# A change to a kernel

A Trainium2 kernel in Tile. Each change is traced through the code before it is run; then its result is given, and at the end why.

## The inputs

From the reference program:

~~~python
D_MODEL = 1024
BATCH = 1
SEQ = 256
DEPTH = 2
MIX_WIDTH = D_MODEL
SGU_CHUNK = 128
SGU_WIDTH = MIX_WIDTH // 2
SGU_GROUPS = 4
SGU_GROUP_DIM = SGU_WIDTH // SGU_GROUPS
ATT_WIDTH = MIX_WIDTH - SGU_WIDTH
ATT_HEAD_DIM = 64
ATT_HEADS = ATT_WIDTH // ATT_HEAD_DIM
IDX_HEADS = 4
IDX_HEAD_DIM = 64
TOPK_MAX = 256
ROPE_THETA = 500000.0
ROPE_FRACTION = 4
D_FF = 2816
Q_BLOCK = 128
RMS_EPS = 1e-6
N_MOD = 9
OFF_SGU_U = 0
OFF_SGU_V = OFF_SGU_U + SGU_WIDTH
OFF_Q = OFF_SGU_V + SGU_WIDTH
OFF_K = OFF_Q + ATT_WIDTH
OFF_V = OFF_K + ATT_WIDTH
OFF_IQ = OFF_V + ATT_WIDTH
OFF_IK = OFF_IQ + IDX_HEADS * IDX_HEAD_DIM
OFF_IW = OFF_IK + IDX_HEAD_DIM
PROJ_WIDTH = OFF_IW + IDX_HEADS
GRID_W = 64
CTX_LEN = 256
N_MIXERS = 2
N_ATTN_LAYERS = (DEPTH + N_MIXERS - 1) // N_MIXERS
N_LRU_LAYERS = DEPTH // N_MIXERS
HEAD_DIM = 64
N_HEADS = D_MODEL // HEAD_DIM
N_KV_HEADS = 4
GQA_GROUP = N_HEADS // N_KV_HEADS
WINDOW = 128
BLOCK = 128
ROPE_BASE = 10000.0
D_RNN = 1280
CONV_W = 4
def setup_inputs(seed=0):
    out = dict(first_inputs(seed))
    for name, value in second_inputs(seed + 1).items():
        if name != "x":
            out[name + "_2"] = value
    return out
def setup_inputs(seed=0):
    import zlib
    import numpy as np
    out = dict(_drawn_inputs(seed))
    spreads = {}
    factors = {'ada_b': 3.473,
     'norm_ffn1': 8.0,
     'norm_mix': 5.043,
     'sgu_b': 8.0,
     'norm_ffn2': 8.0,
     'final_norm': 8.068,
     'attn_sink_2': 64.0,
     'lru_conv_b_2': 18.49,
     'lru_b_a_2': 200.0,
     'lru_b_i_2': 200.0,
     'ada_b_2': 6.196,
     'norm_g_2': 3.566,
     'lru_w_a_2': 6.678,
     'lru_w_i_2': 3.135}
    for name, (base, spread) in spreads.items():
        noise = np.random.default_rng([zlib.crc32(name.encode()), seed]).standard_normal(out[name].shape)
        drawn = base * np.exp(spread * noise) if base else spread * noise
        out[name] = __import__('jax').numpy.asarray(drawn.astype(out[name].dtype))
    for name, factor in factors.items():
        out[name] = (out[name] * factor).astype(out[name].dtype)
    return out
~~~

## The kernel

This version passes the check below. Parts that the changes do not touch are left out, as marked.

~~~python
from contextlib import ExitStack
import numpy as np
import concourse.bass as bass
import concourse.tile as tile
from concourse import mybir
from concourse._compat import with_exitstack
F = mybir.dt.float32
FR = mybir.dt.float32r
I32 = mybir.dt.int32
AF = mybir.ActivationFunctionType
OP = mybir.AluOpType
AX = mybir.AxisListType
D = 1024
S = 256
KT = D // 128
DFF = 2816
DFF2 = 4096
DRNN = 1280
# ... lines 19 to 22 left out
C_ID, C_LOW, C_UP, C_INV, C_ROPE = 0, 128, 256, 384, 392
C_W = 648
def constants():
# ... lines 26 to 30 left out
    inv = (10000.0 ** (-np.arange(0, 32, 2) / 32)).astype(np.float32)
    n = np.arange(S)
    ar = (n // 64).astype(np.float32)[:, None] * inv
    ac = (n % 64).astype(np.float32)[:, None] * inv
# ... lines 35 to 37 left out
    sin = (np.sin(ang) * sign).reshape(2, 128, 64).transpose(1, 0, 2)
    c[:, C_ROPE:C_ROPE + 128] = cos.reshape(128, 128)
    c[:, C_ROPE + 128:] = sin.reshape(128, 128)
    c[:, C_INV:C_INV + 8] = (500000.0 ** (-np.arange(0, 16, 2) / 16)).astype(np.float32)
    return c
class Step:
# ... lines 44 to 51 stand in the diff
    n = int(np.prod(dims))
    v = t[:, :n]
    if len(dims) == 1:
        return v
    if len(dims) == 2:
# ... lines 57 to 63 stand in the diff
        pool = lambda name, bufs, **k: ctx.enter_context(tc.tile_pool(name=name, bufs=bufs, **k))
        self.p_const = pool("const", 1)
        self.p_raw = pool("raw", self.RAW)
        self.p_hi = pool("whi", self.HI)
        self.p_lo = pool("wlo", self.HI)
        self.p_g = pool("g", 26)
        self.p_h = pool("h", 12)
        self.p_sm = pool("sm", 6)
        self.p_ps = pool("ps", 8, space=bass.MemoryType.PSUM)
        self.uid = 0
        self.steps = []
# ... lines 75 to 77 left out
    def const(self, n, name, dt=F):
        return self.p_const.tile([128, n], dt, name=name, tag=name)
    def g(self, dt=F):
        return self.p_g.tile([128, 1024], dt, name=self.name("g"), tag="g")
    def h(self, dt=F):
        return self.p_h.tile([128, 512], dt, name=self.name("h"), tag="h")
    def sm(self):
        return self.p_sm.tile([128, 32], F, name=self.name("s"), tag="s")
    def ps(self):
        return self.p_ps.tile([128, 512], F, name=self.name("ps"), tag="ps")
    def st(self, out, fn, chunks=(), pe=0.0, needs=(), gives=(), glue=False):
        out.append(Step(fn, list(chunks), pe, list(needs), list(gives), glue))
    def load(self, ch):
        nc = self.nc
        if ch.pre is not None:
            ch.pre()
        ch.raw = self.p_raw.tile([128, 1024], F, name=self.name("raw"), tag="raw")
        v = shaped(ch.raw, ch.dims)
# ... lines 96 to 102 stand in the diff
        lo = self.p_lo.tile([128, 1024], FR, name=self.name("wl"), tag="wl")
        n = ch.n
        nc.scalar.copy(out=hi[:, :n], in_=ch.raw[:, :n])
        nc.vector.tensor_tensor(out=lo[:, :n], in0=ch.raw[:, :n], in1=hi[:, :n].bitcast(F), op=OP.subtract)
        ch.hi, ch.lo = shaped(hi, ch.dims), shaped(lo, ch.dims)
# ... lines 108 to 138 stand in the diff
            return main
        total = sum(s.pe for s in main) or 1.0
        out, j, t = [], 0, 0.0
        for s in main:
            out.append(s)
            t += s.pe
            while j < len(aux) and (j + 1) * total <= t * len(aux) * 1.0001:
                out.append(aux[j])
# ... lines 147 to 149 left out
    def merge(main, fill, plan):
# ... lines 151 to 153 left out
        tm, tf = sum(s.pe for s in main), sum(s.pe for s in fill) or 1.0
# ... lines 155 to 157 left out
        while i < len(main) or j < len(fill):
            rm = ready(main[i]) if i < len(main) else float("inf")
            rf = ready(fill[j]) if j < len(fill) else float("inf")
            if i < len(main) and main[i].pe == 0 and rm < float("inf"):
                take = main
            elif j < len(fill) and fill[j].pe == 0 and rf < float("inf"):
                take = fill
            elif i < len(main) and main[i].glue:
                take = main
            elif j < len(fill) and fill[j].glue:
                take = fill
            elif rm <= t and not (rf <= t and df / tf < plan(dm / tm)):
                take = main
            elif rf <= t or rf < rm:
                take = fill
            else:
                take = main
            if take is main:
                s, r, i = main[i], rm, i + 1
# ... lines 177 to 180 left out
            assert r < float("inf"), (s.needs, i, j)
# ... lines 182 to 188 left out
            out.append(s)
        return out
    def put_split(self, hi, lo, src):
        self.nc.scalar.copy(out=hi, in_=src)
        self.nc.vector.tensor_tensor(out=lo, in0=src, in1=hi.bitcast(F), op=OP.subtract)
    def rstd(self, ss, n=1):
        nc = self.nc
        r = self.sm()
        nc.vector.tensor_scalar(out=r[:, :n], in0=ss, scalar1=1.0 / D, scalar2=EPS, op0=OP.mult, op1=OP.add)
        nc.gpsimd.tensor_tensor(out=r[:, 8:8 + n], in0=r[:, :n], in1=self.mhalf[:, :n], op=OP.pow)
        return r[:, 8:8 + n]
    def mm3(self, out, wh, wl, xh, xl, first, last):
        mm = self.nc.tensor.matmul
        mm(out, wh, xh, start=first, stop=False)
        mm(out, wh, xl, start=False, stop=False)
        mm(out, wl, xh, start=False, stop=last)
    def setup(self):
# ... lines 206 to 225 stand in the diff
        nc.vector.memset(one[:, :128], 1.0)
        self.ones = self.const(128, "ones", FR)
        nc.vector.tensor_copy(out=self.ones, in_=one[:, :128])
        self.ccol = self.const(24, "ccol")
# ... lines 230 to 236 stand in the diff
        nc.vector.tensor_copy(out=pf[:, :2], in_=pos)
# ... lines 238 to 244 stand in the diff
        c2 = float(np.float32(np.floor((two_pi - c1) * 2 ** 21) / 2 ** 21))
        c3 = float(np.float32(two_pi - c1 - c2))
        for out, quarter in ((self.rsin, 0.0), (self.rcos, 0.25)):
            k, r = self.sm(), self.sm()
            kk, rr = k[:, :16], r[:, :16]
            nc.vector.tensor_scalar(out=kk, in0=an[:, :16], scalar1=float(1.0 / two_pi), scalar2=quarter,
                                    op0=OP.mult, op1=OP.add)
            nc.vector.tensor_scalar(out=kk, in0=kk, scalar1=magic, scalar2=None, op0=OP.add)
            nc.vector.tensor_scalar(out=kk, in0=kk, scalar1=magic, scalar2=None, op0=OP.subtract)
            src = an[:, :16]
            for cpart in (c1, c2, c3):
                nc.vector.scalar_tensor_tensor(out=rr, in0=kk, scalar=-cpart, in1=src, op0=OP.mult, op1=OP.add)
                src = rr
            if quarter:
                nc.vector.tensor_scalar(out=rr, in0=rr, scalar1=float(np.pi / 2), scalar2=None, op0=OP.add)
# ... lines 260 to 273 stand in the diff
        nc.tensor.transpose(p[:, :110], rows[:110, :128], self.ident[:110, :110])
        nc.vector.tensor_copy(out=self.lv, in_=p[:, :110])
        lam = self.lv[:, 90:110]
        a, e, y, q = self.sm()[:, :20], self.sm()[:, :20], self.sm()[:, :20], self.sm()[:, :20]
        nc.vector.tensor_scalar(out=a, in0=lam, scalar1=-1.0, scalar2=None, op0=OP.mult)
        nc.vector.tensor_tensor(out=e, in0=lam, in1=a, op=OP.min)
        nc.scalar.activation(out=e, in_=e, func=AF.Exp)
        nc.vector.tensor_scalar(out=y, in0=e, scalar1=2.0, scalar2=None, op0=OP.add)
# ... lines 282 to 285 left out
        for n in range(17, 0, -2):
            nc.vector.tensor_tensor(out=q, in0=q, in1=e, op=OP.mult)
            nc.vector.tensor_scalar(out=q, in0=q, scalar1=2.0 / n, scalar2=None, op0=OP.add)
        nc.vector.tensor_tensor(out=q, in0=q, in1=y, op=OP.mult)
        nc.vector.scalar_tensor_tensor(out=q, in0=a, scalar=0.0, in1=q, op0=OP.max, op1=OP.add)
# ... lines 291 to 299 stand in the diff
        return g
    def ada(self, w, b, j, c0, kind, dst, gain=None):
        nc, out = self.nc, []
        st = {}
        col = slice(j * D, (j + 1) * D)
        def pre():
            st["acc"] = self.g()
# ... lines 307 to 318 stand in the diff
            if gain is not None:
                st["gain"] = self.bcast_row(gain)
        self.st(out, parts, gives=[((id(dst), 0), 3.0)])
        def fin():
            hi, lo = st["hi"], st["lo"]
            d = self.g()
            for c in range(2):
                p = self.ps()
                cs = slice(c * 512, (c + 1) * 512)
                nc.tensor.matmul(p, self.ones, hi[:, cs], start=True, stop=False)
                nc.tensor.matmul(p, self.ones, lo[:, cs], start=False, stop=True)
                if kind == "scale":
                    nc.vector.scalar_tensor_tensor(out=d[:, cs], in0=p, scalar=1.0, in1=st["gain"][:, cs],
                                                   op0=OP.add, op1=OP.mult)
                elif kind == "gate":
                    nc.vector.tensor_tensor(out=d[:, cs], in0=p, in1=st["gain"][:, cs], op=OP.mult)
                else:
                    nc.scalar.activation(out=d[:, cs], in_=p, func=AF.Copy, scale=0.5 if kind == "half" else 1.0)
            dst[0] = d
            st.clear()
        self.st(out, fin, pe=0.9, needs=[(id(dst), 0)], gives=[((id(dst), 1), 1.5)])
        return out
    def adas(self, *vectors):
        out, late = [], None
        for v in vectors:
            v = list(v)
            fin = v.pop()
            if late is not None:
                v.insert(2, late)
            late = fin
            out += v
        return out + [late]
    def norm(self, x, A, SH, hT, e, vec_events=False):
        nc = self.nc
        chains, trs = [], []
        for tt in range(2):
            st = {}
            def chain(tt=tt, st=st):
# ... lines 357 to 360 left out
                nc.vector.tensor_tensor(out=h, in0=h, in1=SH[0], op=OP.add)
# ... lines 362 to 364 left out
            def tr(tt=tt, st=st):
                if tt == 0:
                    hT[:] = [self.g(FR).rearrange("p (k t) -> p k t", k=4) for _ in range(4)]
                h = st.pop("h")
                for half in range(2):
                    p = self.blocks_T(h[:, half * 512:(half + 1) * 512], 4)
                    ts = slice(tt * 128, (tt + 1) * 128)
# ... lines 372 to 374 left out
            self.st(trs, tr, pe=1.0, needs=[(e, "h", tt)], gives=[((e, "T", tt), 2.2)])
        return chains + trs
    def in_mm(self, p, m, chunks, hT):
        for k in range(KT):
            ch, kk = chunks[k // 4], k % 4
            cs = slice(m * 128, (m + 1) * 128)
            self.mm3(p[:, m], ch.hi[:, kk, cs], ch.lo[:, kk, cs], hT[k // 4][:, kk], hT[2 + k // 4][:, kk],
                     k == 0, k == KT - 1)
    def in_pair(self, out, w, c0, hT, done, needs=(), gives=()):
        ch = [Chunk([(None, w[h * 512:(h + 1) * 512, c0:c0 + 256].rearrange("(k p) c -> p k c", p=128))], (4, 256))
              for h in range(2)]
        st = {}
        def a():
            st["p"] = self.ps().rearrange("p (m t) -> p m t", m=2)
            self.in_mm(st["p"], 0, ch, hT)
        def b():
            self.in_mm(st["p"], 1, ch, hT)
            for c in ch:
                c.hi = c.lo = None
            done(st.pop("p"))
        self.st(out, a, ch, 2.65, needs=needs)
        self.st(out, b, [], 2.65, gives=gives, glue=True)
# ... lines 397 to 399 left out
    def tok_chunks(self, out, w, r0, nk, c0, n, src, done, needs=(), gives=()):
        st = {}
        for q in range(nk // 2):
            rows = slice(r0 + q * 256, r0 + (q + 1) * 256)
            ch = Chunk([(None, w[rows, c0:c0 + n].rearrange("(k p) c -> p k c", p=128))], (2, n))
            def fn(q=q, ch=ch):
                if q == 0:
                    st["p"] = [self.ps(), self.ps()]
                mm = self.nc.tensor.matmul
                for kk in range(2):
                    k = q * 2 + kk
                    xh, xl = src(k)
                    for tt in range(2):
                        ts = slice(tt * 128, (tt + 1) * 128)
                        o = st["p"][tt][:, :n]
                        mm(o, xh[:, ts], ch.hi[:, kk], start=k == 0, stop=False)
                        mm(o, xh[:, ts], ch.lo[:, kk], start=False, stop=False)
                        mm(o, xl[:, ts], ch.hi[:, kk], start=False, stop=k == nk - 1)
                ch.hi = ch.lo = None
                if q == nk // 2 - 1:
                    done(st.pop("p"))
            self.st(out, fn, [ch], 2.65 * n / 512, needs=needs if q == 0 else (), gives=gives if q == nk // 2 - 1 else ())
    def out_mm(self, acc, ch, ah, al, tt, first, last):
        mm = self.nc.tensor.matmul
        ts = slice(tt * 128, (tt + 1) * 128)
        for c in range(2):
            cs = slice(c * 512, (c + 1) * 512)
            o = acc[2 * tt + c]
            mm(o, ah[:, ts], ch.hi[:, cs], start=first, stop=False)
            mm(o, ah[:, ts], ch.lo[:, cs], start=False, stop=False)
        for c in range(2):
            cs = slice(c * 512, (c + 1) * 512)
            mm(acc[2 * tt + c], al[:, ts], ch.hi[:, cs], start=False, stop=last)
    def out_steps(self, w, order, act, e, finish, gives, tail=4):
        per, acc = [], []
        nk = len(order)
        chs = {k: Chunk([(None, w[k * 128:(k + 1) * 128, :])], (D,)) for k in order}
        def use(k, tts):
            if k == order[0] and 0 in tts:
                acc[:] = [self.ps() for _ in range(4)]
            for tt in tts:
                self.out_mm(acc, chs[k], act[k][0], act[k][1], tt, k == order[0], k == order[-1])
                if k == order[-1]:
                    finish(acc, tt)
            if 1 in tts:
                chs[k].hi = chs[k].lo = act[k] = None
        for k in order[:nk - tail]:
            out = []
            self.st(out, lambda k=k: use(k, (0, 1)), [chs[k]], 2.65, needs=[(e, "a", k)])
            per.append(out)
        last = []
        for tt in range(2):
            for k in order[nk - tail:]:
                self.st(last, lambda tt=tt, k=k: use(k, (tt,)), [chs[k]] if tt == 0 else [], 1.32,
                        needs=[(e, "a", k)], gives=[gives(tt)] if k == order[-1] else (), glue=tt + k > order[nk - tail])
        return per, last
    def add_gated(self, x, y, tt, G):
        nc = self.nc
        for c in range(2):
            cs = slice(c * 512, (c + 1) * 512)
            u = self.h()
            nc.vector.tensor_tensor(out=u, in0=y[c], in1=G[0][:, cs], op=OP.mult)
            nc.vector.tensor_tensor(out=x[:, tt, cs], in0=x[:, tt, cs], in1=u, op=OP.add)
    def add_normed(self, x, y, tt, G):
# ... lines 464 to 468 left out
        nc.vector.tensor_tensor(out=ss[:, 2:3], in0=ss[:, 0:1], in1=ss[:, 1:2], op=OP.add)
        r = self.rstd(ss[:, 2:3])
        for c in range(2):
            cs = slice(c * 512, (c + 1) * 512)
            u = self.h()
            nc.vector.scalar_tensor_tensor(out=u, in0=y[c], scalar=r, in1=G[0][:, cs], op0=OP.mult, op1=OP.mult)
            nc.vector.tensor_tensor(out=x[:, tt, cs], in0=x[:, tt, cs], in1=u, op=OP.add)
# ... lines 476 to 485 left out
        out, st = [], {}
# ... lines 487 to 520 left out
    def ctx_out(self, out, w, r0, nk, act, y, first, needs, gives):
        nc = self.nc
        def done(c):
            def fn(p):
                cs = slice(c * 512, (c + 1) * 512)
                if first and c == 0:
                    y[:] = [self.g(), self.g()]
                for tt in range(2):
                    if first:
                        nc.scalar.copy(out=y[tt][:, cs], in_=p[tt])
                    else:
                        nc.vector.tensor_tensor(out=y[tt][:, cs], in0=y[tt][:, cs], in1=p[tt], op=OP.add)
                if c == 1:
                    act[:] = [None] * nk
# ... lines 535 to 569 left out
    def mix(self, l, hT, e, finish, gives):
        nc, t = self.nc, self.t
        w = t["mix_w_in"][l]
        out, st = [], {}
        Q0, K0, V0, I0 = 1024, 1536, 2048, 2560
        tsl = [slice(0, 128), slice(128, 256)]
        def prep_sgu():
            raw = self.h().rearrange("p (g s) -> p g s", g=4)
# ... lines 578 to 722 left out
        def pv(m):
            o = self.ps()
            for j in range(3):
                for a in range(2):
                    rows = slice(a * 64, a * 64 + 64)
# ... lines 728 to 735 left out
                st["at"] = self.act_tile()
# ... lines 737 to 765 left out
        E = lambda *k: (e,) + k
        self.tok_chunks(out, w, 0, KT, I0, 324, ht, got_i, needs=hn, gives=[(E("i"), 4.5)])
        self.tok_chunks(out, w, 0, KT, K0, 512, ht, got_qk("k"), gives=[(E("kt"), 5.5)])
        self.st(out, prep_i)
        self.st(out, idx_T, pe=0.7, needs=[E("i")], gives=[(E("iT"), 1.5)])
# ... lines 771 to 775 left out
        self.st(out, k_T, pe=0.9, needs=[E("kt")])
        self.tok_chunks(out, w, 0, KT, V0, 512, ht, got_v)
        self.st(out, q_T, pe=0.9, needs=[E("qt")], gives=[(E("qT"), 1.2)])
        self.st(out, lambda: topk(0), gives=[(E("k0"), 6.0)])
        self.st(out, prep_sgu, gives=[(E("sw"), 4.0)])
        self.tok_chunks(out, w, 0, KT, 512, 512, ht, got_va)
        self.st(out, lambda: scores(1), pe=3.5, needs=[E("k1"), E("qT")], gives=[(E("P1"), 10.0)])
        self.in_pair(out, w, 0, hT, got_u(0), gives=[(E("u0"), 0.8)])
        self.st(out, lambda: scores(0), pe=1.8, needs=[E("k0")], gives=[(E("P0"), 8.0)])
        self.in_pair(out, w, 256, hT, got_u(1), gives=[(E("u1"), 0.8)])
        self.st(out, hT.clear)
        self.st(out, sgu_T, pe=0.5, needs=[E("sw")], gives=[(E("swT"), 1.0)])
# ... lines 788 to 811 left out
    def attn(self, hT, is_x, kv, e, finish, gives, y=None):
        nc, t = self.nc, self.t
        w = t["attn_w_qkv_2"][0]
        out, st = [], {}
        tsl = [slice(0, 128), slice(128, 256)]
        def got_kv(p):
            ks = []
            for _ in range(2):
# ... lines 820 to 822 left out
                ks.append(k)
            v = self.h().rearrange("p (t c) -> p t c", t=2)
            st["kd"] = []
            for tt in range(2):
# ... lines 827 to 829 left out
                if is_x:
# ... lines 831 to 834 left out
                st["kd"].append(kd)
            kv.append((ks, v))
# ... lines 837 to 844 left out
        def got_q(c):
            def got(p):
                st[f"qt{c}"] = []
                for tt in range(2):
                    q = self.h().rearrange("p (n k) -> p n k", k=64)
                    src = p[tt].rearrange("p (n k) -> p n k", k=64)
                    if is_x:
# ... lines 852 to 854 left out
                    st[f"qt{c}"].append(q)
            return got
        def q_T(c):
            q = self.g().rearrange("p (m t) -> p m t", m=4)
            for tt in range(2):
                p = self.blocks_T(st[f"qt{c}"][tt].rearrange("p n k -> p (n k)"), 4).rearrange("p (m t) -> p m t", m=4)
                nc.scalar.activation(out=q[:, :, tsl[tt]], in_=p, func=AF.Copy, scale=0.125)
            st[f"qt{c}"] = None
            st[f"q{c}"] = q
        def scores(j, tt):
            src = kv[::-1] if is_x else kv
# ... lines 866 to 869 left out
            for b in range(4 // per):
                p = self.ps().rearrange("p (h k) -> p h k", k=n)
                for i in range(per):
# ... lines 873 to 875 left out
                    for s, (ks, _) in enumerate(src):
                        nc.tensor.matmul(p[:, i, s * 256:(s + 1) * 256], q, ks[j // 2][:, j % 2, a],
                                         start=True, stop=True)
                if is_x:
                    o = p[:, 0, (1 - tt) * 128:(2 - tt) * 128]
                    nc.vector.tensor_tensor(out=o, in0=o, in1=self.up if tt else self.low, op=OP.add)
                nc.vector.tensor_reduce(out=mx[:, b * per:(b + 1) * per], in_=p, axis=AX.X, op=OP.max)
                banks.append(p)
            sk = self.sink[:, 4 * j:4 * j + 4]
            nc.vector.tensor_tensor(out=mx[:, 0:4], in0=mx[:, 0:4], in1=sk, op=OP.max)
            nc.vector.tensor_scalar(out=mx[:, 4:8], in0=mx[:, 0:4], scalar1=-1.0, scalar2=None, op0=OP.mult)
            nc.vector.tensor_tensor(out=mx[:, 8:12], in0=sk, in1=mx[:, 4:8], op=OP.add)
            nc.scalar.activation(out=mx[:, 8:12], in_=mx[:, 8:12], func=AF.Exp)
            P = []
            for i in range(4):
                if i % per == 0:
                    P.append(self.h().rearrange("p (h k) -> p h k", k=n))
                nc.scalar.activation(out=P[-1][:, i % per], in_=banks[i // per][:, i % per], func=AF.Exp,
                                     bias=mx[:, 4 + i:5 + i], accum_out=mx[:, 12 + i:13 + i])
            nc.vector.tensor_tensor(out=mx[:, 12:16], in0=mx[:, 12:16], in1=mx[:, 8:12], op=OP.add)
# ... lines 896 to 900 left out
        def p_T(j, tt):
            nk = 4 if is_x else 2
            if tt == 0:
                st[f"PT{j}"] = [(self.g() if is_x else self.h()).rearrange("p (k t) -> p k t", t=256) for _ in range(4)]
# ... lines 905 to 913 left out
        def pv(j):
            src = kv[::-1] if is_x else kv
            nk = 2 * len(src)
            ah, al = self.act_tile()
            for mm_ in range(2):
                o = self.ps()
# ... lines 920 to 927 left out
        def prep():
            tab = self.h()[:, :256]
            nc.sync.dma_start(out=tab, in_=t["cst"][:, C_ROPE:])
            st["rope"] = tab.rearrange("p (f t k) -> p f t k", f=2, t=2)
        if is_x:
# ... lines 933 to 935 left out
        E = lambda *k: (e,) + k
        z = 1.0 if is_x else 0.5
        self.tok_chunks(out, w, 0, KT, 1024, 512, ht, got_kv, needs=[E("T", 0), E("T", 1)], gives=[(E("kt"), 5.0)])
        self.tok_chunks(out, w, 0, KT, 0, 512, ht, got_q(0), gives=[(E("q0"), 5.0)])
        self.st(out, k_T, pe=0.9, needs=[E("kt")])
        self.tok_chunks(out, w, 0, KT, 512, 512, ht, got_q(1), gives=[(E("q1"), 5.0)])
        self.st(out, lambda: q_T(0), pe=0.9, needs=[E("q0")], gives=[(E("qT0"), 1.5)])
        self.st(out, hT.clear)
        self.st(out, lambda: q_T(1), pe=0.9, needs=[E("q1")], gives=[(E("qT1"), 1.5)])
        for n in range(9):
            if n < 8:
                j, tt = n // 2, n % 2
                self.st(out, lambda j=j, tt=tt: scores(j, tt), pe=3.5 * z, needs=[E(f"qT{j // 2}"), "kv"] if is_x else
                        [E(f"qT{j // 2}")], gives=[(E("P", j, tt), 7.0)])
            if n:
                j, tt = (n - 1) // 2, (n - 1) % 2
                self.st(out, lambda j=j, tt=tt: p_T(j, tt), pe=1.8 * z, needs=[E("P", j, tt)], gives=[(E("PT", j, tt), 1.5)])
                if tt:
                    self.st(out, lambda j=j: pv(j), pe=3.3 * z, needs=[E("PT", j, 0), E("PT", j, 1)],
                            gives=[(E("a", 2 * j + i), 1.5) for i in range(2)])
        def clear():
            st.clear()
            if is_x:
                kv.clear()
        self.st(out, clear, gives=[] if is_x else [("kv", 0.0)])
        if not is_x:
            self.ctx_out(out, t["attn_w_o_2"][0], 0, 8, act, y, True, [E("a", k) for k in range(8)], [((e, "y"), 1.0)])
            return out
        per, last = self.out_steps(t["attn_w_o_2"][0], list(range(8)), act, e, finish, gives)
        for s in per:
            out += s
        return out + last
    def lru(self, hT, is_x, carry, e, finish, gives):
# ... lines 969 to 984 stand in the diff
                                                       in1=u[:, m, lo:hi], op0=OP.mult, op1=OP.add)
                ux = self.g(FR).rearrange("p (s m t) -> p s m t", s=2, m=2)
# ... lines 987 to 1040 stand in the diff
                nc.scalar.activation(out=ge, in_=p, func=AF.Gelu_apprx_tanh)
                nc.vector.tensor_tensor(out=ge, in0=ge, in1=st.pop(f"y{n}"), op=OP.mult)
# ... lines 1043 to 1064 stand in the diff
            out += s
        return out + last
    def build(self, upto=99):
        nc, t = self.nc, self.t
        self.setup()
        x, c = self.xr, self.cr
        cell = lambda: [None]
        def vecs(w, b, l, j, c0, gains, kinds):
            cells = [cell(), cell(), cell()]
            steps = [self.ada(w[l], b[l], 3 * j + n, c0, kind, cl, gain)
                     for n, kind, cl, gain in zip((1, 0, 2), kinds, cells, gains)]
            return cells, steps
        xs, kv = [], []
        carry = self.const(20, "carry")
        ws, bs = t["ada_w"], t["ada_b"]
        for l in range(2):
            for j, nm in enumerate(("ffn1", "mix", "ffn2")):
                v = vecs(ws, bs, l, j, 0, (t["norm_" + nm][l], None, None),
                         ("scale", "copy", "copy" if nm == "mix" else "half"))
                xs.append((v, nm, l))
        ws, bs, ng = t["ada_w_2"], t["ada_b_2"], t["norm_g_2"]
        kinds = ("scale", "copy", "gate")
        gains = lambda l, j: (ng[l][2 * j], None, ng[l][2 * j + 1])
        for l in range(2):
            for j, nm in enumerate(("attn" if l == 0 else "lru", "mlp")):
                xs.append((vecs(ws, bs, l, j, 8, gains(l, j), kinds), nm, l))
        cs = [(vecs(ws, bs, 0, 0, 16, gains(0, 0), kinds), "attn"), (vecs(ws, bs, 0, 1, 16, gains(0, 1), kinds), "mlp"),
              (vecs(ws, bs, 1, 0, 16, gains(1, 0), kinds), "lru")]
        fill = []
        for i, ((cells, _), nm) in enumerate(cs):
# ... lines 1095 to 1097 left out
            if nm == "attn":
                fill += self.attn(hT, False, kv, e, None, None, y=y)
            elif nm == "mlp":
                fill += self.ctx_mlp(t["mlp_w1_2"][0], t["mlp_w2_2"][0], hT, y, e)
            else:
                fill += self.lru(hT, False, carry, e, None, None)
            if nm != "lru":
                def fin(y=y, G=G):
                    for tt in range(2):
                        self.add_normed(c, [y[tt][:, :512], y[tt][:, 512:]], tt, G)
                    y.clear()
                    G[0] = None
                self.st(fill, fin, needs=[(e, "y"), (id(G), 1)], gives=[((f"c{i + 1}", "x", tt), 8.0) for tt in range(2)])
# ... lines 1111 to 1119 stand in the diff
            hT, e = [], f"x{i}"
            if i == 6:
                self.st(main, self.final_norm, needs=[("x6", "y", 0), ("x6", "y", 1)],
                        gives=[(("x6", "x", tt), 5.0) for tt in range(2)])
            main += self.norm(x, A, SH, hT, e)
# ... lines 1125 to 1130 left out
            if nm == "mix":
                body = self.mix(l, hT, e, finish, gives)
            elif nm == "attn":
                body = self.attn(hT, True, kv, e, finish, gives)
            elif nm == "lru":
                body = self.lru(hT, True, carry, e, finish, gives)
            elif nm == "mlp":
                body = self.mlp(self.sqrelu_pair, t["mlp_w1_2"][l], t["mlp_w2_2"][l], hT, e, finish, gives)
            else:
# ... lines 1140 to 1145 stand in the diff
        self.emit(self.merge(main, fill, self.plan))
        y = t["out"][0].rearrange("(t p) d -> p t d", p=128)
        if upto == 6:
            self.final_norm()
        for tt in range(2):
            nc.sync.dma_start(out=y[:, tt], in_=x[:, tt])
# ... lines 1152 to 1154 left out
    def final_norm(self):
        nc, x = self.nc, self.xr
        gn = self.bcast_row(self.t["final_norm"])
        for tt in range(2):
# ... lines 1159 to 1166 left out
_INS = ["x", "c", "positions", "ada_w", "ada_b", "norm_ffn1", "ffn1_w_in", "ffn1_w_out", "norm_mix", "mix_w_in",
        "sgu_w", "sgu_b", "mix_w_out", "norm_ffn2", "ffn2_w_in", "ffn2_w_out", "final_norm", "c_2", "ctx_2", "c_ctx_2",
        "ada_w_2", "ada_b_2", "norm_g_2", "mlp_w1_2", "mlp_w2_2", "attn_w_qkv_2", "attn_w_o_2", "attn_sink_2",
        "lru_w_in_2", "lru_conv_w_2", "lru_conv_b_2", "lru_w_a_2", "lru_b_a_2", "lru_w_i_2", "lru_b_i_2", "lru_lam_2",
        "lru_w_out_2"]
def kernel(**inputs):
# ... lines 1173 to 1176 left out
    data["cst"] = constants()
# ... lines 1178 to 1181 left out
    aps["out"] = nc.dram_tensor("out_0_dram", (1, S, D), F, kind="ExternalOutput").ap()
# ... lines 1183 to 1186 left out
~~~

## The check

Each version is built for the chip and then run in the instruction-level simulator with its race detector on. The run must end, and the outputs must be finite and agree with the reference within bounds. A version can fail by a data race, a semaphore race, a deadlock, NaN or inf, wrong values, a read of memory that it has not written, or a refusal by the build. The simulator fills memory that was never written with NaN and refuses most reads of bytes that still belong to an earlier tile. Tile gives a tile its slot at its first write; tiles of one tag take their slots in the order in which the code first writes them, while other ready work may be reordered; a deadlock over slots is found when the kernel is built. The race detector takes semaphore waits and drains, with what follows from them, as order. Queue order serves between TensorE's matmuls and transposes, except in the row-tile case below; on another engine it does not order a compute instruction's write after an earlier compute instruction's read, whatever the distance. It also counts as data races, when nothing orders them, two engines on one PSUM bank and 32-partition quadrant, reads included; two matmuls from different row tiles of one tiling mode into one bank and quadrant; and two Pool instructions in which different Q7 cores both read or both write the same 16 partitions, the cores being counted from each operand's start partition. A wait on an engine's compute instruction covers its earlier compute instructions. Most reads of SBUF or PSUM bytes last written under another tensor's name are refused, padding included.

## Change 1, to the kernel above

~~~diff
--- before.py
+++ after.py
@@ -44,8 +44,8 @@
     def __init__(self, fn, chunks, pe, needs, gives, glue):
         self.fn, self.chunks, self.pe, self.needs, self.gives, self.glue = fn, chunks, pe, needs, gives, glue
 class Chunk:
-    def __init__(self, parts, dims, split=True, pre=None):
-        self.parts, self.dims, self.split, self.pre = parts, dims, split, pre
+    def __init__(self, parts, dims, use=None, pre=None):
+        self.parts, self.dims, self.use, self.pre = parts, dims, use, pre
         self.n = int(np.prod(dims))
         self.raw = self.hi = self.lo = None
 def shaped(t, dims):
@@ -57,7 +57,7 @@
         return v.rearrange("p (a b) -> p a b", a=dims[0])
     return v.rearrange("p (a b c) -> p a b c", a=dims[0], b=dims[1])
 class Builder:
-    LD, LS, RAW, HI = 12, 2, 5, 5
+    LS, RAW, HI = 2, 5, 5
     CG = 2
     def __init__(self, ctx, tc, t):
         self.tc, self.nc, self.t = tc, tc.nc, t
@@ -96,7 +96,9 @@
         for sel, ap in ch.parts:
             nc.sync.dma_start(out=v if sel is None else v[:, sel], in_=ap)
     def split(self, ch):
-        if not ch.split:
+        if ch.use is not None:
+            ch.use(ch.raw)
+            ch.raw = None
             return
         nc = self.nc
         hi = self.p_hi.tile([128, 1024], FR, name=self.name("wh"), tag="wh")
@@ -108,31 +110,25 @@
         ch.raw = None
     def emit(self, steps):
         chunks = [c for s in steps for c in s.chunks]
-        loaded = done = need = live = 0
+        loaded = done = need = 0
         held = []
         for s in steps:
             need += len(s.chunks)
             while True:
                 held = [c for c in held if c.hi is not None]
-                ahead = sum(c.split for c in chunks[need:done])
-                if loaded < min(len(chunks), need + self.LD) and live < self.RAW:
+                ahead = sum(c.use is None for c in chunks[need:done])
+                if loaded < len(chunks) and loaded - done < self.RAW:
                     self.load(chunks[loaded])
                     loaded += 1
-                    live += 1
-                elif done < loaded and (done < need or ahead < self.LS) and (not chunks[done].split or len(held) < self.HI):
+                elif done < loaded and (done < need or ahead < self.LS) and (chunks[done].use or len(held) < self.HI):
                     self.split(chunks[done])
-                    if chunks[done].split:
-                        live -= 1
+                    if chunks[done].use is None:
                         held.append(chunks[done])
                     done += 1
                 else:
                     break
-            assert done >= need, (len(held), live)
+            assert done >= need, (len(held), loaded, done, need)
             s.fn()
-            for c in s.chunks:
-                if not c.split:
-                    c.raw = None
-                    live -= 1
     @staticmethod
     def weave(main, aux):
         if not aux:
@@ -206,20 +202,14 @@
         nc, t = self.nc, self.t
         cst = self.const(C_ROPE, "cst")
         nc.scalar.dma_start(out=cst, in_=t["cst"][:, :C_ROPE])
-        cc = self.g()
+        cc = self.h()
         for j, nm in enumerate(("c", "c_2", "c_ctx_2")):
             src = t[nm] if nm == "c_ctx_2" else t[nm][0]
             nc.scalar.dma_start(out=cc[8 * j:8 * j + 8, :128], in_=src.rearrange("(k p) -> k p", p=128))
-        pos = self.p_const.tile([128, 2], I32, name="pos", tag="pos")
-        nc.scalar.dma_start(out=pos, in_=t["positions"][0].rearrange("(t p) -> p t", p=128),
-                            allow_slow_non_contiguous=True)
-        self.xr = self.const(2 * D, "xr").rearrange("p (t d) -> p t d", t=2)
-        self.cr = self.const(2 * D, "cr").rearrange("p (t d) -> p t d", t=2)
-        nc.scalar.dma_start(out=self.xr, in_=t["x"][0].rearrange("(t p) d -> p t d", p=128))
-        nc.scalar.dma_start(out=self.cr, in_=t["ctx_2"][0].rearrange("(t p) d -> p t d", p=128))
         self.ident = cst[:, C_ID:C_ID + 128]
         self.low = cst[:, C_LOW:C_LOW + 128]
         self.up = cst[:, C_UP:C_UP + 128]
+        self.inv = cst[:, C_INV:C_INV + 8]
         self.mhalf = self.const(8, "mhalf")
         nc.vector.memset(self.mhalf, -0.5)
         one = self.h()
@@ -230,7 +220,16 @@
         p = self.ps()
         nc.tensor.transpose(p[:, :24], cc[:24, :128], self.ident[:24, :24])
         nc.scalar.activation(out=self.ccol, in_=p[:, :24], func=AF.Silu)
-        inv = cst[:, C_INV:C_INV + 8]
+        self.xr = self.const(2 * D, "xr").rearrange("p (t d) -> p t d", t=2)
+        self.cr = self.const(2 * D, "cr").rearrange("p (t d) -> p t d", t=2)
+    def load_x(self):
+        for tt in range(2):
+            self.nc.sync.dma_start(out=self.xr[:, tt], in_=self.t["x"][0, tt * 128:(tt + 1) * 128, :])
+    def setup_rope(self):
+        nc, t = self.nc, self.t
+        pos = self.p_const.tile([128, 2], I32, name="pos", tag="pos")
+        nc.sync.dma_start(out=pos, in_=t["positions"][0].rearrange("(t p) -> p t", p=128),
+                          allow_slow_non_contiguous=True)
         self.rcos = self.const(16, "rcos").rearrange("p (t k) -> p t k", t=2)
         self.rsin = self.const(16, "rsin").rearrange("p (t k) -> p t k", t=2)
         pf = self.sm()
@@ -238,7 +237,7 @@
         an = self.sm()
         ang = an[:, :16].rearrange("p (t k) -> p t k", t=2)
         nc.vector.tensor_tensor(out=ang, in0=pf[:, :2, None].to_broadcast([128, 2, 8]),
-                                in1=inv[:, None, :].to_broadcast([128, 2, 8]), op=OP.mult)
+                                in1=self.inv[:, None, :].to_broadcast([128, 2, 8]), op=OP.mult)
         magic = 12582912.0
         two_pi = 2.0 * np.pi
         c1 = float(np.float32(6.28125))
@@ -260,14 +259,22 @@
             lim = 3.1415925
             nc.vector.tensor_scalar(out=rr, in0=rr, scalar1=lim, scalar2=-lim, op0=OP.min, op1=OP.max)
             nc.scalar.activation(out=out, in_=rr.rearrange("p (t k) -> p t k", t=2), func=AF.Sin)
-        rows = self.g()
+    def setup_ctx(self):
+        nc, t = self.nc, self.t
+        nc.sync.dma_start(out=self.cr, in_=t["ctx_2"][0].rearrange("(t p) d -> p t d", p=128))
+        self.sink = self.const(16, "sink")
+        sk = t["attn_sink_2"]
+        nc.sync.dma_start(out=self.sink, in_=bass.AP(tensor=sk.tensor, offset=sk.offset, ap=[[0, 128], [1, 16]]))
+    def setup_lru(self):
+        nc, t = self.nc, self.t
+        rows = self.h()
         self.lv = self.const(110, "lv")
         r0 = 0
         self.lvo = {}
         for nm, ap in (("cw", t["lru_conv_w_2"][0]), ("cb", t["lru_conv_b_2"]), ("ba", t["lru_b_a_2"][0]),
                        ("bi", t["lru_b_i_2"][0]), ("lam", t["lru_lam_2"][0])):
             n = ap.shape[0] * 10
-            nc.scalar.dma_start(out=rows[r0:r0 + n, :128], in_=ap.rearrange("a (m p) -> (a m) p", p=128))
+            nc.sync.dma_start(out=rows[r0:r0 + n, :128], in_=ap.rearrange("a (m p) -> (a m) p", p=128))
             self.lvo[nm] = r0
             r0 += n
         p = self.ps()
@@ -291,9 +298,6 @@
         self.kl = self.const(40, "kl")
         nc.vector.tensor_scalar(out=self.kl[:, :20], in0=q, scalar1=-8.0, scalar2=None, op0=OP.mult)
         nc.vector.tensor_scalar(out=self.kl[:, 20:], in0=q, scalar1=-4.0, scalar2=None, op0=OP.mult)
-        self.sink = self.const(16, "sink")
-        sk = t["attn_sink_2"]
-        nc.scalar.dma_start(out=self.sink, in_=bass.AP(tensor=sk.tensor, offset=sk.offset, ap=[[0, 128], [1, 16]]))
     def bcast_row(self, ap):
         g = self.g()
         self.nc.sync.dma_start(out=g, in_=bass.AP(tensor=ap.tensor, offset=ap.offset, ap=[[0, 128], [1, D]]))
@@ -307,12 +311,12 @@
             nc.gpsimd.memset(st["acc"], 0.0)
             nc.sync.dma_start(out=st["acc"][0:1, :], in_=b[None, col])
         for k in range(KT):
-            ch = Chunk([(None, w[k * 128:(k + 1) * 128, col])], (D,), split=False, pre=pre if k == 0 else None)
-            def fn(k=k, ch=ch):
+            def use(raw, k=k):
                 a = st["acc"]
-                nc.vector.scalar_tensor_tensor(out=a, in0=ch.raw, scalar=self.ccol[:, c0 + k:c0 + k + 1],
+                nc.vector.scalar_tensor_tensor(out=a, in0=raw, scalar=self.ccol[:, c0 + k:c0 + k + 1],
                                                in1=a, op0=OP.mult, op1=OP.add)
-            self.st(out, fn, [ch])
+            ch = Chunk([(None, w[k * 128:(k + 1) * 128, col])], (D,), use=use, pre=pre if k == 0 else None)
+            self.st(out, lambda: None, [ch])
         def parts():
             st["hi"], st["lo"] = self.g(FR), self.g(FR)
             self.put_split(st["hi"], st["lo"], st.pop("acc"))
@@ -969,16 +973,16 @@
         nc, t = self.nc, self.t
         w = t["lru_w_in_2"][0]
         out, st = [], {"sc": {}}
-        lv, o = self.lv, self.lvo
+        col = lambda nm, j: self.lv[:, self.lvo[nm] + j:self.lvo[nm] + j + 1]
         act = [None] * 10
         def got_rec(n):
             def got(p):
                 u = self.h().rearrange("p (m t) -> p m t", m=2)
                 for m in range(2):
                     c = 2 * n + m
-                    tap = lambda j: lv[:, o["cw"] + 10 * j + c:o["cw"] + 10 * j + c + 1]
+                    tap = lambda j: col("cw", 10 * j + c)
                     nc.vector.tensor_scalar(out=u[:, m], in0=p[:, m], scalar1=tap(2),
-                                            scalar2=lv[:, o["cb"] + c:o["cb"] + c + 1], op0=OP.mult, op1=OP.add)
+                                            scalar2=col("cb", c), op0=OP.mult, op1=OP.add)
                     for j, lo, hi in ((0, 2, 256), (1, 1, 256), (3, 0, 255)):
                         sh = j - 2
                         nc.vector.scalar_tensor_tensor(out=u[:, m, lo:hi], in0=p[:, m, lo + sh:hi + sh], scalar=tap(j),
@@ -987,54 +991,52 @@
                 self.put_split(ux[:, 0], ux[:, 1], u)
                 st[f"u{n}"], st[f"x{n}"] = u, ux
             return got
-        def gates(n, chs):
+        def gates(n, d, ch):
             def fn():
-                ux, u = st[f"x{n}"], st[f"u{n}"]
-                rs, is_, as_ = [], [], []
-                for d, ch in enumerate(chs):
-                    for mat, bias, res in ((0, "ba", rs), (1, "bi", is_)):
-                        p = self.ps().rearrange("p (m t) -> p m t", m=2)
-                        for m in range(2):
-                            cs = slice(m * 128, (m + 1) * 128)
-                            for k in range(2):
-                                self.mm3(p[:, m], ch.hi[:, mat, k, cs], ch.lo[:, mat, k, cs], ux[:, 0, k], ux[:, 1, k],
-                                         k == 0, k == 1)
-                        s = self.h().rearrange("p (m t) -> p m t", m=2)
-                        for m in range(2):
-                            b = o[bias] + 10 * d + 2 * n + m
-                            nc.scalar.activation(out=s[:, m], in_=p[:, m], func=AF.Sigmoid, bias=lv[:, b:b + 1])
-                        res.append(s)
-                    ch.hi = ch.lo = None
-                for d in range(2):
-                    nc.vector.tensor_tensor(out=is_[d], in0=is_[d], in1=u, op=OP.mult)
-                    a = self.h().rearrange("p (m t) -> p m t", m=2)
+                ux = st[f"x{n}"]
+                for mat, bias in ((0, "ba"), (1, "bi")):
+                    if d == 0:
+                        st[f"{bias}{n}"] = self.g().rearrange("p (d m t) -> p d m t", d=2, m=2)
+                    p = self.ps().rearrange("p (m t) -> p m t", m=2)
                     for m in range(2):
-                        c = 10 * d + 2 * n + m
-                        nc.scalar.activation(out=a[:, m], in_=rs[d][:, m], func=AF.Exp, scale=self.kl[:, c:c + 1])
-                        nc.scalar.activation(out=rs[d][:, m], in_=rs[d][:, m], func=AF.Tanh,
-                                             scale=self.kl[:, 20 + c:21 + c])
-                    as_.append(a)
-                ys = []
-                for d in range(2):
-                    a, r, i = as_[d], rs[d], is_[d]
-                    nc.scalar.activation(out=r, in_=r, func=AF.Sqrt, scale=-1.0)
-                    nc.vector.scalar_tensor_tensor(out=r, in0=a, scalar=1.0, in1=r, op0=OP.add, op1=OP.mult)
-                    nc.vector.tensor_tensor(out=i, in0=i, in1=r, op=OP.mult)
-                    y = self.h().rearrange("p (m t) -> p m t", m=2)
+                        cs = slice(m * 128, (m + 1) * 128)
+                        for k in range(2):
+                            self.mm3(p[:, m], ch.hi[:, mat, k, cs], ch.lo[:, mat, k, cs], ux[:, 0, k], ux[:, 1, k],
+                                     k == 0, k == 1)
                     for m in range(2):
-                        c = 10 * d + 2 * n + m
-                        v = (lambda z: z[:, m, ::-1]) if d else (lambda z: z[:, m])
-                        nc.vector.tensor_tensor_scan(out=v(y), data0=v(a), data1=v(i),
-                                                     initial=carry[:, c:c + 1] if is_x else 0.0, op0=OP.mult, op1=OP.add)
-                        if not is_x:
-                            z = 0 if d else 255
-                            nc.vector.tensor_copy(out=carry[:, c:c + 1], in_=y[:, m, z:z + 1])
-                    ys.append(y)
-                st[f"x{n}"] = st[f"u{n}"] = None
-                if is_x:
-                    nc.vector.tensor_tensor(out=ys[1], in0=ys[1], in1=ys[0], op=OP.add)
-                    st[f"y{n}"] = ys[1]
+                        nc.scalar.activation(out=st[f"{bias}{n}"][:, d, m], in_=p[:, m], func=AF.Sigmoid,
+                                             bias=col(bias, 10 * d + 2 * n + m))
+                ch.hi = ch.lo = None
+                if d:
+                    i = st[f"bi{n}"]
+                    nc.vector.tensor_tensor(out=i, in0=i, in1=st[f"u{n}"][:, None].to_broadcast([128, 2, 2, 256]),
+                                            op=OP.mult)
+                    st[f"x{n}"] = st[f"u{n}"] = None
             return fn
+        def decay(n):
+            r = st[f"ba{n}"]
+            a = st[f"a{n}"] = self.g().rearrange("p (d m t) -> p d m t", d=2, m=2)
+            for d in range(2):
+                for m in range(2):
+                    c = 10 * d + 2 * n + m
+                    nc.scalar.activation(out=a[:, d, m], in_=r[:, d, m], func=AF.Exp, scale=self.kl[:, c:c + 1])
+                    nc.scalar.activation(out=r[:, d, m], in_=r[:, d, m], func=AF.Tanh, scale=self.kl[:, 20 + c:21 + c])
+        def scan(n):
+            a, r, i = st.pop(f"a{n}"), st.pop(f"ba{n}"), st.pop(f"bi{n}")
+            nc.scalar.activation(out=r, in_=r, func=AF.Sqrt, scale=-1.0)
+            nc.vector.scalar_tensor_tensor(out=r, in0=a, scalar=1.0, in1=r, op0=OP.add, op1=OP.mult)
+            nc.vector.tensor_tensor(out=i, in0=i, in1=r, op=OP.mult)
+            for d in range(2):
+                c0 = 10 * d + 2 * n
+                for m in range(2):
+                    v = (lambda z: z[:, d, m, ::-1]) if d else (lambda z: z[:, d, m])
+                    nc.vector.tensor_tensor_scan(out=v(r), data0=v(a), data1=v(i), op0=OP.mult, op1=OP.add,
+                                                 initial=carry[:, c0 + m:c0 + m + 1] if is_x else 0.0)
+                if not is_x:
+                    nc.vector.tensor_copy(out=carry[:, c0:c0 + 2], in_=r[:, d, :, 0 if d else 255])
+            if is_x:
+                y = st[f"y{n}"] = self.h().rearrange("p (m t) -> p m t", m=2)
+                nc.vector.tensor_tensor(out=y, in0=r[:, 0], in1=r[:, 1], op=OP.add)
         def got_gate(n):
             def got(p):
                 ge = self.h().rearrange("p (m t) -> p m t", m=2)
@@ -1043,22 +1045,44 @@
                 self.put_act(act, 2 * n, ge)
             return got
         E = lambda *k: (e,) + k
-        gsteps = []
-        for n in range(5):
-            self.in_pair(out, w, DRNN + n * 256, hT, got_rec(n), needs=[E("T", 0), E("T", 1)] if n == 0 else (),
-                         gives=[(E("u", n), 5.0)])
-            chs = [Chunk([(slice(mat, mat + 1), t[nm][0, d, n].rearrange("(k p) c -> p k c", p=128)[:, None])
-                          for mat, nm in ((0, "lru_w_a_2"), (1, "lru_w_i_2"))], (2, 2, 256)) for d in range(2)]
-            self.st(gsteps, gates(n, chs), chs, 5.2, needs=[E("u", n)] + (["carry"] if is_x else []),
-                    gives=[(E("y", n), 16.0)] + ([("carry", 16.0)] if not is_x else []))
-            if n >= 1:
-                out.append(gsteps[n - 1])
-        out.append(gsteps[4])
+        def rec(n):
+            o = []
+            self.in_pair(o, w, DRNN + n * 256, hT, got_rec(n), needs=[E("T", 0), E("T", 1)] if n == 0 else (),
+                         gives=[(E("u", n), 6.0)])
+            return o
+        def gate_mm(n):
+            o = []
+            for d in range(2):
+                ch = Chunk([(slice(mat, mat + 1), t[nm][0, d, n].rearrange("(k p) c -> p k c", p=128)[:, None])
+                            for mat, nm in ((0, "lru_w_a_2"), (1, "lru_w_i_2"))], (2, 2, 256))
+                self.st(o, gates(n, d, ch), [ch], 2.65, needs=[E("u", n)])
+            return o
+        def tail(n):
+            o = []
+            self.st(o, lambda: decay(n))
+            self.st(o, lambda: scan(n), needs=["carry"] if is_x and n == 0 else (), gives=[(E("y", n), 9.0)] +
+                    ([("carry", 6.0)] if not is_x and n == 4 else []))
+            return o
+        def gate(n):
+            o = []
+            self.in_pair(o, w, n * 256, hT, got_gate(n), needs=[E("y", n)],
+                         gives=[(E("a", 2 * n + j), 3.0) for j in range(2)])
+            return o
+        out += rec(0)
+        for n in range(1, 5):
+            r, g, tl = rec(n), gate_mm(n - 1), tail(n - 1)
+            out += [r[0], r[1], g[0], g[1]]
+            if n > 1:
+                out.insert(len(out) - 3, late[0])
+                out.insert(len(out) - 1, late[1])
+            late = tl
+        g = gate_mm(4)
+        out += [g[0], late[0], g[1], late[1]] + tail(4)
         if not is_x:
             self.st(out, lambda: (hT.clear(), st.clear()))
             return out
         for n in range(5):
-            self.in_pair(out, w, n * 256, hT, got_gate(n), gives=[(E("a", 2 * n + j), 3.0) for j in range(2)])
+            out += gate(n)
         self.st(out, lambda: (hT.clear(), st.clear()))
         per, last = self.out_steps(t["lru_w_out_2"][0], list(range(10)), act, e, finish, gives)
         for s in per:
@@ -1111,9 +1135,14 @@
         extra = {0: cs[0][0][1][:2], 2: cs[0][0][1][2:], 3: cs[1][0][1][:2], 5: cs[1][0][1][2:], 6: cs[2][0][1][:2]}
         main = []
         n = min(upto, len(xs))
-        main += self.adas(*xs[0][0][1][:2])
-        self.st(main, lambda: None, gives=[(("x0", "x", 0), 0.0), (("x0", "x", 1), 0.0), (("c0", "x", 0), 0.0),
-                                           (("c0", "x", 1), 0.0)])
+        first = self.adas(*xs[0][0][1][:2])
+        main += first[:8]
+        self.st(main, self.load_x, gives=[(("x0", "x", 0), 0.0), (("x0", "x", 1), 0.0)])
+        main += first[8:]
+        late = []
+        self.st(late, self.setup_rope)
+        self.st(late, self.setup_ctx, gives=[(("c0", "x", 0), 4.0), (("c0", "x", 1), 4.0)])
+        self.st(late, self.setup_lru, pe=0.1)
         for i in range(n):
             (cells, asteps), nm, l = xs[i]
             A, SH, G = cells
@@ -1140,6 +1169,9 @@
                 body = self.mlp(self.swiglu_pair, t[nm + "_w_in"][l], t[nm + "_w_out"][l], hT, e, finish, gives)
             vs = [asteps[2]] + (xs[i + 1][0][1][:2] if i + 1 < n else []) + (extra.get(i, []) if upto > 6 else [])
             cut = len(body) - 8
+            if i == 0:
+                body[8:8] = late
+                cut += len(late)
             main += self.weave(body[:cut], self.adas(*vs)) + body[cut:]
         if upto <= 6:
             fill = []
~~~

### Trace

1. Hunks in order.
 - `Chunk` swaps `split` for a `use` callback. `LD` is dropped.
 - `split` calls `ch.use(ch.raw)`. `emit` limits loads by `loaded - done < self.RAW`; this touches tag "raw" (5 slots) and hi/lo (5 each).
 - `setup`: `cc` moves from tag "g" to "h"; the position, x, ctx, rope, LRU and sink parts move to `load_x`, `setup_rope`, `setup_ctx` and `setup_lru`. Their DMAs go from the scalar queue to sync.
 - `ada`: the multiply-accumulate moves into `use`.
 - `lru`: `gates` is split by direction; `ba`, `bi`, `a` become g tiles `[128,2,2,256]`; `decay`, `scan` and a new step order are added.
 - `build`: `load_x` goes after 8 steps, and three late steps go into body 0 at index 8.

2. Does the raw ring stay within 5 slots? A load happens only with `loaded - done < 5`. Trip 1: five loads give 5-0, so `split(chunks[0])` runs its use; done=1, then load 6 follows. The sixth raw tile is first written after the instruction that last reads the first. With need=1 the loop continues, because `ahead` counts only chunks with `use is None`: all 16 ada chunks are consumed, then two weight chunks are split and `ahead < self.LS` stops it. For a middle step, done is between need and need plus the run. At the end `loaded < len(chunks)` bounds the loads. A needed chunk is split under `done < need`, and hi/lo are guarded by `len(held) < self.HI`. This ring closes.

3. Is `acc` written before `use` reads it? `pre` runs in `load` of chunk k=0: the Pool memset of the whole tile, then the DMA into row 0, then `use` reads it. `self.ccol` comes from `setup`, called first. `parts` pops `acc` at its own step; by then `done >= need` covers all eight chunks, since `need` counts them. `use(raw, k=k)` binds k. Each vector has its own `st`. Closed.

4. Can run-ahead consume too many g slots? Each vector started early holds one `acc`. In x attention the score steps carry no weight chunks, so a run of ada chunks there can be consumed at once. Five vectors are woven over the body (`asteps[2]`, two next, two of cs[2]), so roughly two extra `acc` tiles may be live. Printed g tiles there: q0, q1, four PT and the vectors; act and part of kv are in left-out lines. Fill chunks merged between, where present, count in `ahead` and stop the run after two. The total against 26 cannot be formed from the printed lines; it stays a risk, not a finding.

5. The moved setup. `cc` is [128,512] and only `[:24,:128]` is written and read: three DMAs of 8 rows. `rows` is an h tile, with rows 0..109 written (40+10+20+20+20) and `rows[:110, :128]` read. `self.inv` is a view of the const tile. In `setup_rope` the sm tiles are pf, an and two pairs k, r: six, equal to the pool's 6 slots, and pf is already finished. `setup_lru` takes four. SBUF: 106496+24576+20480+40960+768 for pools plus about 19472 for consts gives 212752 bytes against about 208 KiB, and the change adds no const tile or slot. Space does not grow.

6. Does anything read the moved tiles early? `load_x` gives ("x0","x",tt), which is what norm is keyed on. ("c0","x",tt) is given by `setup_ctx`; until then the fill's need is infinite and `merge` takes main. `self.sink` is set in the same step, before any fill attention. `rcos` is printed only in setup; its uses are in left-out lines, the RoPE of mix being i=1, after body 0. `self.lv` and `self.lvo` were captured when `lru()` was called, which now precedes `setup_lru`; `col` is a lambda evaluated inside step functions, so the read happens after. `self.kl` is also read only in `decay`. `setup_lru` precedes the fill LRU by far, because cs[2]'s vectors are woven in at i=6. Closed.

7. Insertion at `body[8:8]`: `cut = len(body) - 8` is computed before, then grows by 3, so the last eight steps stay the tail. `setup_lru` takes one PSUM bank and frees it within its step. Even with an input pair and four accumulators open, that is seven or fewer of 8 by the printed steps; the swiglu pair's own banks are left out.

8. LRU order. n=1: rec(1)a, rec(1)b, gate0 d0, gate0 d1. n=2: four steps are appended, `len(out) - 3` is r[1], so decay(0) goes before it; then `len(out) - 1` is g[1], so scan(0) goes before it. The result is rec2a, decay0, rec2b, gate1 d0, scan0, gate1 d1. The last is gate4 d0, decay3... here `late` is tail(3), giving gate4 d0, decay3, gate4 d1, scan3, decay4, scan4. Decay n always follows gate n d1, which completed `ba` and `bi`; scan follows decay. The closures `gates(n, d, ch)` and `tail(n)` bind by argument. `out` starts with rec(0), and gate0 follows. Closed.

9. A glued rec b now follows decay instead of a. Decay has pe 0 and no needs, so `merge` takes it at once, then the glue rule takes b. Zero-cost fill steps can intervene.

10. Values. Sigmoid writes each `[:, d, m]`, four slices over two steps, so the whole g tile is written before the multiply. `u[:, None]` broadcasts over d: three free dims, count 2 step 0, 2, 256; matches i. The Trainium skill speaks of 3-D patterns for this layout, which three free dims fit. Sqrt on r with scale -1 takes a tanh of a non-positive product, as before. The scan writes r while reading a and i, and in x the carry column, so r is not an input. Reverse views apply to all three operands.

11. Carry. The ctx scan copies `r[:, d, :, 0 if d else 255]` into two columns c0, c0+1: shape [128,2] both sides, columns 10d+2n+m as before. The x scan(0) needs "carry", given only at n=4 of ctx; scans 1 to 4 come later in main. All twenty columns are written first. Can x block? With need infinite, fill is taken until it gives. The write-read pairs are on VectorE, which needs a semaphore by the Trainium skill's VectorE page; Tile sets it by access tracking.

12. g use in LRU. At scan(n): ba, bi, a of n, ba, bi of n+1, and the ux of n+1 and n+2 give 7, plus 4 for hT: 11. Alone with gains and vectors that is about 17. If ctx LRU and x LRU overlap fully it is 22 plus vectors, near or over 26. The plan that spaces fill is left out. x stalls at scan(0) only if ctx is late; the x5/x6-era vectors let ctx LRU run during the mlp. h use falls: formerly six to ten h tiles in one gate step, now u, y and ge.

13. PSUM in gates: two sequential tiles per direction. Each m half is a separate column group of one bank whose first matmul is `start` after the other half's group has ended. A start clears bits, not data, and the m=0 group is complete by then. Closed.

14. Weighing. No printed access is unordered, unwritten or illegal. The riskiest new accesses are the late reads of `self.lv`, closed by the `col` lambda and the late step order; the remaining doubt is g slots (steps 4 and 12), which would show as a build deadlock. The forecast is a pass, with deadlock the next candidate.

Verdict before the run: it passes the check (chance of passing: 70 in 100).

### Result

The version passed the check.

## Why change 1 passed

A near version deadlocked:

~~~text
DeadlockException: Deadlock detected!
Tile h3375_18766 (needed by I-18767, InstActivation from kernel.py::1006) is waiting for a slot of tag 'h' of pool 'h' (bufs=12); all of that tag's slots are held by h3267_18108, h3296_18294, h3326_18480, h3343_18588, h3350_18622, h3352_18638, h3357_18672, h3359_18688, h3365_18714, h3367_18730, h3368_18734, h3369_18739.
Tile raw3380_18819 (needed by I-18820, InstDMACopy from kernel.py::97) is waiting for a slot of tag 'raw' of pool 'raw' (bufs=5); all of that tag's slots are held by raw3348_18607, raw3355_18657, raw3360_18693, raw3363_18699, raw3373_18751.
[cut]
~~~

From that version to this one:

~~~diff
--- before.py
+++ after.py
@@ -996,4 +996,6 @@
                 ux = st[f"x{n}"]
                 for mat, bias in ((0, "ba"), (1, "bi")):
+                    if d == 0:
+                        st[f"{bias}{n}"] = self.g().rearrange("p (d m t) -> p d m t", d=2, m=2)
                     p = self.ps().rearrange("p (m t) -> p m t", m=2)
                     for m in range(2):
@@ -1002,45 +1004,38 @@
                             self.mm3(p[:, m], ch.hi[:, mat, k, cs], ch.lo[:, mat, k, cs], ux[:, 0, k], ux[:, 1, k],
                                      k == 0, k == 1)
-                    s = self.h().rearrange("p (m t) -> p m t", m=2)
                     for m in range(2):
-                        nc.scalar.activation(out=s[:, m], in_=p[:, m], func=AF.Sigmoid, bias=col(bias, 10 * d + 2 * n + m))
-                    st[f"{bias}{n}{d}"] = s
+                        nc.scalar.activation(out=st[f"{bias}{n}"][:, d, m], in_=p[:, m], func=AF.Sigmoid,
+                                             bias=col(bias, 10 * d + 2 * n + m))
                 ch.hi = ch.lo = None
-                i = st[f"bi{n}{d}"]
-                nc.vector.tensor_tensor(out=i, in0=i, in1=st[f"u{n}"], op=OP.mult)
                 if d:
+                    i = st[f"bi{n}"]
+                    nc.vector.tensor_tensor(out=i, in0=i, in1=st[f"u{n}"][:, None].to_broadcast([128, 2, 2, 256]),
+                                            op=OP.mult)
                     st[f"x{n}"] = st[f"u{n}"] = None
             return fn
         def decay(n):
+            r = st[f"ba{n}"]
+            a = st[f"a{n}"] = self.g().rearrange("p (d m t) -> p d m t", d=2, m=2)
             for d in range(2):
-                r = st[f"ba{n}{d}"]
-                a = self.h().rearrange("p (m t) -> p m t", m=2)
                 for m in range(2):
                     c = 10 * d + 2 * n + m
-                    nc.scalar.activation(out=a[:, m], in_=r[:, m], func=AF.Exp, scale=self.kl[:, c:c + 1])
-                    nc.scalar.activation(out=r[:, m], in_=r[:, m], func=AF.Tanh, scale=self.kl[:, 20 + c:21 + c])
-                st[f"a{n}{d}"] = a
+                    nc.scalar.activation(out=a[:, d, m], in_=r[:, d, m], func=AF.Exp, scale=self.kl[:, c:c + 1])
+                    nc.scalar.activation(out=r[:, d, m], in_=r[:, d, m], func=AF.Tanh, scale=self.kl[:, 20 + c:21 + c])
         def scan(n):
+            a, r, i = st.pop(f"a{n}"), st.pop(f"ba{n}"), st.pop(f"bi{n}")
+            nc.scalar.activation(out=r, in_=r, func=AF.Sqrt, scale=-1.0)
+            nc.vector.scalar_tensor_tensor(out=r, in0=a, scalar=1.0, in1=r, op0=OP.add, op1=OP.mult)
+            nc.vector.tensor_tensor(out=i, in0=i, in1=r, op=OP.mult)
             for d in range(2):
-                r = st[f"ba{n}{d}"]
-                nc.scalar.activation(out=r, in_=r, func=AF.Sqrt, scale=-1.0)
-            ys = []
-            for d in range(2):
-                a, r, i = st.pop(f"a{n}{d}"), st.pop(f"ba{n}{d}"), st.pop(f"bi{n}{d}")
-                nc.vector.scalar_tensor_tensor(out=r, in0=a, scalar=1.0, in1=r, op0=OP.add, op1=OP.mult)
-                nc.vector.tensor_tensor(out=i, in0=i, in1=r, op=OP.mult)
-                y = r
+                c0 = 10 * d + 2 * n
                 for m in range(2):
-                    c = 10 * d + 2 * n + m
-                    v = (lambda z: z[:, m, ::-1]) if d else (lambda z: z[:, m])
-                    nc.vector.tensor_tensor_scan(out=v(y), data0=v(a), data1=v(i),
-                                                 initial=carry[:, c:c + 1] if is_x else 0.0, op0=OP.mult, op1=OP.add)
-                    if not is_x:
-                        z = 0 if d else 255
-                        nc.vector.tensor_copy(out=carry[:, c:c + 1], in_=y[:, m, z:z + 1])
-                ys.append(y)
+                    v = (lambda z: z[:, d, m, ::-1]) if d else (lambda z: z[:, d, m])
+                    nc.vector.tensor_tensor_scan(out=v(r), data0=v(a), data1=v(i), op0=OP.mult, op1=OP.add,
+                                                 initial=carry[:, c0 + m:c0 + m + 1] if is_x else 0.0)
+                if not is_x:
+                    nc.vector.tensor_copy(out=carry[:, c0:c0 + 2], in_=r[:, d, :, 0 if d else 255])
             if is_x:
-                nc.vector.tensor_tensor(out=ys[1], in0=ys[1], in1=ys[0], op=OP.add)
-                st[f"y{n}"] = ys[1]
+                y = st[f"y{n}"] = self.h().rearrange("p (m t) -> p m t", m=2)
+                nc.vector.tensor_tensor(out=y, in0=r[:, 0], in1=r[:, 1], op=OP.add)
         def got_gate(n):
             def got(p):
~~~

The fragile place is the x LRU's last group, `out += [g[0], late[0], g[1], late[1]]`. There `gate_mm(4)`'s second step is written before `scan(3)`, so group 3's tiles are still live.

In the near version every Sigmoid result took its own h tile and `decay` took two more. Live at that point are:
- y0 to y2: 3
- group 3's Sigmoid tiles: 4
- u4: 1
- group 4's first direction: 2
- group 3's two `a` tiles: 2

That makes 12, all of `bufs=12`. The next Sigmoid tile is the thirteenth, and each of the twelve has a reader written after it: `scan(3)` for group 3's six tiles, the multiply at the end of the same gate step for u4, and later steps for the rest. The message fits: a Sigmoid activation waits for tag 'h' with twelve held, and three held names are far apart (h3267, h3296, h3326), likely y0 to y2. The raw wait is likely a consequence.

Here `st[f"{bias}{n}"] = self.g()` and the `self.g()` in `decay` put those tiles in tag "g". At the same point h holds y0 to y2 and u4, four tiles. The LRU's g tiles are ba3, bi3, a3, ba4, bi4, ux4 and four of hT, ten of 26.

On a chip. No chip run of this version is shown, and a pass in the simulator leaves that open.

The trace in hindsight. The forecast was right. Steps 8 and 12 come nearest: 8 derives the order in which `scan(3)` follows `gate_mm(4)`'s second step, and 12 says "h use falls". Neither counts h at that point, and step 14 names `self.lv` as the riskiest access, whereas h slots were the tight place in the near version.

The "x5/x6-era vectors" of step 12 hold: key 5 of `extra` carries `cs[1][0][1][2:]`, the gate vector that the ctx mlp's `fin` needs before the ctx LRU has its input, and key 6 carries the first two vectors of cs[2].

Steps 4 and 12 rest on left-out lines and estimates for g ("about 17", "near or over 26"). The pass settles that the g slots suffice, and also the doubts over PSUM tiles in step 7 and the carry wait in step 11.

To carry over. When a fused step is split and interleaved with the next group's steps, count per pool tag the tiles live at each first write, last group included, and, where the new tile would exceed the tag's `bufs`, see that a step freeing one of them is written earlier or move tiles to a tag with room.
